# A change to a kernel

A Trainium2 kernel in raw Bass. Each change is traced through the code before it is run; then its result is given, and at the end why.

## The inputs

From the reference program:

~~~python
D_MODEL = 1024
BATCH = 1
SEQ = 256
DEPTH = 2
DEC_BATCH = 8
DEC_SEQ = 8
PAST_LEN = 1024
PAGE_SIZE = 128
HEAD_DIM = 64
N_MIX_HEADS = D_MODEL // HEAD_DIM
POOL_GROUPS = 4
POOL_WINDOWS = (2, 4, 8, 16)
POOL_GRP = HEAD_DIM
POOL_DIM = POOL_GROUPS * POOL_GRP
POOL_PAST = max(POOL_WINDOWS) - 1
ATT_HEADS = (N_MIX_HEADS - POOL_GROUPS) // 2
ATT_DIM = ATT_HEADS * HEAD_DIM
RET_HEADS = N_MIX_HEADS - POOL_GROUPS - ATT_HEADS
RET_DIM = RET_HEADS * HEAD_DIM
MIX_DIM = POOL_DIM + ATT_DIM + RET_DIM
IN_COLS = POOL_DIM + 3 * ATT_DIM + 4 * RET_DIM
MOBA_BLOCK = 256
MOBA_TOPK = 3
Q_BLOCK = 128
RET_CHUNK = 128
D_FF = ((8 * D_MODEL // 3 + 127) // 128) * 128
EPS = 1e-6
kernel_name = "hybrid_pool_moba_retention_step"
_drawn_inputs = setup_inputs
def setup_inputs(seed: int = 0) -> dict:
    key = jax.random.key(seed)
    ks = jax.random.split(key, 20)
    f32 = jnp.float32
    n_pages = PAST_LEN // PAGE_SIZE
    n_pool = (DEC_BATCH * n_pages * 5 + 3) // 4
    def nrm(k, shape, s):
        return jax.random.normal(k, shape, f32) * s
    page_table = jax.random.permutation(ks[6], n_pool)[:DEC_BATCH * n_pages].reshape(DEC_BATCH, n_pages).astype(jnp.int32)
    return {
        "x_prompt": nrm(ks[0], (BATCH, SEQ, D_MODEL), 1.0),
        "x_sample": nrm(ks[1], (DEC_BATCH, DEC_SEQ, D_MODEL), 1.0),
        "cache_k": nrm(ks[2], (DEPTH, n_pool, PAGE_SIZE, ATT_HEADS, HEAD_DIM), 1.0),
        "cache_v": nrm(ks[3], (DEPTH, n_pool, PAGE_SIZE, ATT_HEADS, HEAD_DIM), 1.0),
        "state_pool": nrm(ks[4], (DEPTH, DEC_BATCH, POOL_PAST, POOL_DIM), 1.0),
        "state_ret": nrm(ks[5], (DEPTH, DEC_BATCH, RET_HEADS, HEAD_DIM, HEAD_DIM), 0.1),
        "page_table": page_table,
        "norm_ffn1": 1.0 + nrm(ks[7], (DEPTH, D_MODEL), 0.02),
        "ffn1_w_in": nrm(ks[8], (DEPTH, D_MODEL, 2 * D_FF), D_MODEL ** -0.5),
        "ffn1_w_out": nrm(ks[9], (DEPTH, D_FF, D_MODEL), D_FF ** -0.5),
        "norm_mix": 1.0 + nrm(ks[10], (DEPTH, D_MODEL), 0.02),
        "w_in": nrm(ks[11], (DEPTH, D_MODEL, IN_COLS), D_MODEL ** -0.5),
        "pool_w": nrm(ks[12], (DEPTH, POOL_GROUPS, POOL_GRP, POOL_GRP), POOL_GRP ** -0.5),
        "pool_scale": 1.0 + nrm(ks[13], (DEPTH, POOL_DIM), 0.1),
        "w_out": nrm(ks[14], (DEPTH, MIX_DIM, D_MODEL), MIX_DIM ** -0.5),
        "norm_ffn2": 1.0 + nrm(ks[15], (DEPTH, D_MODEL), 0.02),
        "ffn2_w_in": nrm(ks[16], (DEPTH, D_MODEL, 2 * D_FF), D_MODEL ** -0.5),
        "ffn2_w_out": nrm(ks[17], (DEPTH, D_FF, D_MODEL), D_FF ** -0.5),
        "norm_final": 1.0 + nrm(ks[18], (D_MODEL,), 0.02),
    }
def setup_inputs(seed=0):
    import zlib
    import numpy as np
    out = dict(_drawn_inputs(seed))
    spreads = {}
    factors = {'norm_ffn1': 3.554, 'norm_final': 8.431, 'pool_scale': 4.111, 'norm_ffn2': 8.0}
    for name, (base, spread) in spreads.items():
        noise = np.random.default_rng([zlib.crc32(name.encode()), seed]).standard_normal(out[name].shape)
        drawn = base * np.exp(spread * noise) if base else spread * noise
        out[name] = __import__('jax').numpy.asarray(drawn.astype(out[name].dtype))
    for name, factor in factors.items():
        out[name] = (out[name] * factor).astype(out[name].dtype)
    return out
~~~

## The kernel

This version passes the check below. Parts that the changes do not touch are left out, as marked.

~~~python
from contextlib import ExitStack
import numpy as np
import concourse.bass as bass
from concourse import mybir
F32 = mybir.dt.float32
F32R = mybir.dt.float32r
I32 = mybir.dt.int32
ALU = mybir.AluOpType
ACT = mybir.ActivationFunctionType
AX = mybir.AxisListType.X
P = 128
D = 1024
KT = D // P
DEPTH = 2
SEQ = 256
NB, NT = 8, 8
SMP = NB * NT
TOK = SEQ + SMP
HD = 64
H = 6
HDIM = H * HD
POOL = 256
WINDOWS = (2, 4, 8, 16)
PAST = 15
# ... lines 25 to 28 left out
FF = 2816
# ... lines 30 to 37 left out
ZU, ZQA, ZKA, ZVA, ZQR, ZKR, ZVR, ZG = 0, 2, 5, 8, 11, 14, 17, 20
# ... lines 39 to 42 left out
def constants():
    f = np.float32
    c = {}
    c["ident"] = np.eye(P, dtype=f)
# ... lines 47 to 54 left out
    i = np.arange(SEQ)[None, None, :]
# ... lines 56 to 63 left out
    own = np.full((2 * H * NT, NB // 2, SMP), -BIG)
    for p in range(NB // 2):
# ... lines 66 to 72 left out
    kd[:, 0] = ATT_SCALE * g[None] ** (SEQ - 1 - np.arange(P))[:, None]
# ... lines 74 to 76 left out
    head = 2 * np.arange(3)[None, :] + (np.arange(P) // HD)[:, None]
    c["q_decay"] = (g[head][:, :, None] ** (key_j + 1)[None, None, :]).astype(f)
    c["c_decay"] = (g[head] ** NT).astype(f)
    c["own_b"] = (key_b[:, None] == np.arange(NB)[None, :]).astype(f)
    w = np.array(WINDOWS)[2 * np.arange(2)[None, :] + (np.arange(P) // HD)[:, None]]
    c["inv_cnt"] = (1.0 / np.minimum(w[:, :, None], np.arange(1, SEQ + 1)[None, None, :])).astype(f)
# ... lines 83 to 88 left out
def build(nc, A, C, O):
# ... lines 90 to 94 left out
    with ctx:
        x = sb("x", [P, KT, TOK])
        h_hi = sb("h_hi", [P, KT, TOK], F32R)
        h_lo = sb("h_lo", [P, KT, TOK], F32R)
# ... lines 99 to 101 left out
        rstd = sb("rstd", [P, TOK])
        ssq = sb("ssq", [P, 2, TOK])
        gains = sb("gains", [P, NORMS * KT + 4])
        cst = {n: sb(n, list(C[n].shape)) for n in C}
        ident, head_mean = cst["ident"], cst["head_mean"]
        ones = sb("ones", [P, P])
        eps = sb("eps", [P, 1])
        pages = sb("pages", [1, NB * PAGES], I32)
        wbd = sb("wbd", [P, 2, P])
# ... lines 111 to 115 left out
        tmp = sb("tmp", [P, 2460])
        t_gate = tmp[:, 0:640].rearrange("p (a n) -> p a n", a=2)
        t_up = tmp[:, 640:1280].rearrange("p (a n) -> p a n", a=2)
        t_sil = tmp[:, 1280:1920].rearrange("p (a n) -> p a n", a=2)
# ... lines 120 to 133 left out
        g_hi = at("g_hi", [P, KT, TOK], F32R, zone_at, 0)
        g_lo = at("g_lo", [P, KT, TOK], F32R, zone_at, 10)
        act_hi = at("act_hi", [P, FT, TOK], F32R, arena_at, 0)
        act_lo = at("act_lo", [P, FT, TOK], F32R, arena_at, 27.5)
        z = at("z", [P, ZT, TOK], F32, arena_at, 0)
        vbuf = at("vbuf", [P, 2, PAGES, HDIM], F32, arena_at, 0)
        kr_tok = at("kr_tok", [P, 3, HDIM], F32, arena_at, 28.75)
        vr_tok = at("vr_tok", [P, 3, HDIM], F32, arena_at, 33.25)
        va_tok = at("va_tok", [P, 2, HDIM], F32, arena_at, 37.75)
# ... lines 143 to 146 left out
        pt_p = at("pt_p", [P, 2, 3 * P], F32, arena_at, 54)
# ... lines 148 to 151 left out
        v_bd = [at("v_bd0", [SMP, NB, HD], F32, arena_at, 57), at("v_bd1", [SMP, NB, HD], F32, arena_at, 47.25)]
        att_p = [at("att_p0", [P, 3 * P], F32, arena_at, 59), at("att_p1", [P, 3 * P], F32, zone_at, 17.25)]
        att_s = [at("att_s0", [SMP, SMP], F32, arena_at, 60.5), at("att_s1", [SMP, SMP], F32, zone_at, 18.75)]
        s0 = at("s0", [P, 3, NB, HD], F32, arena_at, 60.75)
        o_sq = at("o_sq", [P, 3, TOK], F32, arena_at, 66.75)
        pre_tok = at("pre_tok", [NB * PAST, POOL], F32, arena_at, 70.5)
        sp_new = at("sp_new", [P, 3, HD], F32, arena_at, 71.5)
        q_dec = at("q_dec", [P, 3, NB, 2, NT], F32, zone_at, 15.75)
        o_past = at("o_past", [P, 3, SMP], F32, zone_at, 19)
# ... lines 161 to 164 left out
        ps = ctx.enter_context(nc.psum_tensor("ps", [P, 8, 512], F32))
# ... lines 166 to 189 left out
        u_out, pre_in = sem("u_out"), sem("pre_in")
        tr_done, tr_act, tr_dve = sem("tr_done"), sem("tr_act"), sem("tr_dve")
        s_done, s_max, s_exp, p_norm = sem("s_done"), sem("s_max"), sem("s_exp"), sem("p_norm")
        pt_done, pt_evac, oa_done, oa_hi = sem("pt_done"), sem("pt_evac"), sem("oa_done"), sem("oa_hi")
        r_done, r_mask, or_done = sem("r_done"), sem("r_mask"), sem("or_done")
# ... lines 195 to 197 left out
        vbd_ok, vbd_used, sp_done = sem("vbd_ok"), sem("vbd_used"), sem("sp_done")
        st_smp, st_prm = sem("st_smp"), sem("st_prm")
        u_ext, pool_d, pool_mm, pool_hi = sem("u_ext"), sem("pool_d"), sem("pool_mm"), sem("pool_hi")
# ... lines 201 to 216 left out
        def y_smp(buf, half, p):
            return buf[HD * half:HD * half + HD, 2:5, bass.ds(p * 16 + SEQ, 16)].rearrange("p f (b q) -> p b f q", b=2)
        def o_smp(half):
            return ps[HD * half:HD * half + HD, 7, 0:192].rearrange("p (b f x) -> p b f x", b=2, f=3)[:, :, :, 8 * half:8 * half + 8]
        def wait_apart(engine, semaphore, value):
            engine.wait_ge(semaphore, value)
            engine.sem_inc(waited, 1)
        block = ctx.enter_context(nc.Block())
        bc2 = lambda ap: ap.unsqueeze(1).to_broadcast([P, 2, TOK])
        @block.sync
        def _(sp_e):
# ... lines 228 to 231 left out
            def ffn_in_first(w, layer, half):
                for slot in range(2):
                    cols = slice(slot * FF, slot * FF + 256)
                    load(w[layer:layer + 1, :, cols].rearrange("a (k p) c -> p (a k) c", p=P), slot, half, 16, 8)
            def ffn_in(w, L, c0, start=0):
                with sp_e.Fori(start, FT // 2) as i:
                    for slot in range(2):
                        cols = bass.ds(i * 256 + slot * FF, 256)
                        load(w[bass.ds(L, 1), :, cols].rearrange("a (k p) c -> p (a k) c", p=P),
# ... lines 241 to 249 left out
            def square(w, L, c0, at_c, slot, cols=256):
                src = w[bass.ds(L, 1), :, at_c].rearrange("a (k p) c -> p (a k) c", p=P)
                load(src, slot, c0, 8 * cols // P, 8)
            sp_e.dma_start(ident[:], C["ident"]).then_inc(x_loaded, 16)
# ... lines 254 to 257 left out
            with sp_e.Fori(0, DEPTH) as L:
# ... lines 259 to 264 left out
                square(A["w_in"], L, half0 + (C_MIX // 2 + 5), slice(2560, 2816), 0)
                square(A["w_in"], L, half0 + (C_MIX // 2 + 5), slice(2816, 2944), 1, cols=P)
                for slot in range(2):
                    square(A["w_out"], L, half0 + C_WO // 2, slice(256 * slot, 256 * slot + 256), slot)
                sp_e.wait_ge(u_out, 2 * L + 2)
                sp_e.dma_start(O["pool_prompt"][bass.ds(L, 1), 0].rearrange("a t c -> (a t) c"),
                               u_tok[P - PAST:P, 0, :]).then_inc(stored_kv, 16)
                sp_e.dma_start(O["pool_sample"][bass.ds(L, 1), :, PAST - NT:PAST, :].rearrange("a b t c -> (a b) t c"),
                               u_tok[0:SMP, 1, :]).then_inc(stored_kv, 16)
                sp_e.dma_start(O["pool_sample"][bass.ds(L, 1), :, 0:PAST - NT, :].rearrange("a b t c -> (a b) t c"),
                               A["state_pool"][bass.ds(L, 1), :, NT:PAST, :].rearrange("a b t c -> (a b) t c")
                               ).then_inc(stored_kv, 16)
                sp_e.wait_ge(tr_act, 9 * L + 9)
                for name, src, own in (("k", ka_tok, ka_tok[0:SMP, 2, :]), ("v", va_tok, v_own[:, :])):
# ... lines 279 to 282 left out
                def load_v(p, first):
                    for bb in range(2):
                        if not first:
                            wait_apart(sp_e, pv_done, L * NB + p * 2 + (bb - 1))
# ... lines 287 to 292 left out
                sp_e.wait_ge(pool_d, L + 1)
# ... lines 294 to 299 left out
                sp_e.wait_ge(st_smp, 3 * L + 3)
# ... lines 301 to 306 left out
                for slot in range(2):
                    square(A["w_out"], L, half0 + (C_WO // 2 + 1), slice(512 + 256 * slot, 768 + 256 * slot), slot)
# ... lines 309 to 322 left out
        def _(pool):
            pool.dma_start(pages[:], A["page_table"].rearrange("b n -> (b n)").unsqueeze(0)).then_inc(loaded, 16)
            pool.memset(wbd[:], 0.0).then_inc(prep, 1)
# ... lines 326 to 345 left out
            for n in C:
                if n != "ident":
                    pool.dma_start(cst[n][:], C[n]).then_inc(loaded, 16)
            with pool.Fori(0, DEPTH) as L:
                add_squares(L * 12 + 4)
                pool.wait_ge(chunk_used, L * C_ALL + (C_MIX + 2))
                for t in range(2):
                    for a in range(2):
                        o = HD * a
                        pool.dma_start(wbd[o:o + HD, t, o:o + HD], A["pool_w"][L, 2 * t + a]).then_inc(aux_loaded, 16)
# ... lines 356 to 359 left out
                pool.dma_start(pre_tok[:], A["state_pool"][L].rearrange("b t c -> (b t) c")).then_inc(aux_loaded, 16)
# ... lines 361 to 364 left out
                es = ext[:, 542:910].rearrange("p (t b n) -> p t b n", t=2, b=NB)
                sums = [(tmp[:, a:a + 542].rearrange("p (t n) -> p t n", t=2),
                         tmp[:, a + 542:a + 910].rearrange("p (t b n) -> p t b n", t=2, b=NB)) for a in (0, 910)]
                dm = tmp[:, 1820:2460].rearrange("p (t n) -> p t n", t=2)
                wait_apart(pool, evac_done, L * G_ALL + (GROUPS0 + G_MIX + 12))
                pool.memset(ep[:, :, 0:PAST], 0.0)
                pool.tensor_copy(ep[:, :, PAST:], z[:, ZU:ZU + 2, 0:SEQ])
                for t in range(2):
                    pool.tensor_copy(es[:, t, :, PAST:], z[:, ZU + t, SEQ:].rearrange("p (b n) -> p b n", b=NB)).then_inc(u_ext, 1)
                wait_apart(pool, pre_in, L + 1)
                src_p, src_s = ep, es
                for n, w in enumerate(WINDOWS):
# ... lines 377 to 379 left out
                    pool.tensor_tensor(dst_p[:, :, w - 1:], src_p[:, :, w - 1:], src_p[:, :, w - 1 - s:PAST + SEQ - s], ALU.add)
                    for t in range(2):
                        pool.tensor_tensor(dst_s[:, t, :, w - 1:], src_s[:, t, :, w - 1:],
                                           src_s[:, t, :, w - 1 - s:PAST + NT - s], ALU.add)
                    pool.drain()
                    o, t = HD * (n % 2), n // 2
                    d_p, d_s = dm[o:o + HD, t, 0:SEQ], dm[o:o + HD, t, SEQ:]
                    pool.tensor_tensor(d_p, dst_p[o:o + HD, t, PAST:], cst["inv_cnt"][o:o + HD, t, :], ALU.mult)
                    d_s3 = d_s.rearrange("p (b n) -> p b n", b=NB)
                    pool.tensor_scalar(d_s3, dst_s[o:o + HD, t, :, PAST:], 1.0 / w, None, ALU.mult)
                    pool.drain()
                    pool.tensor_tensor(d_p, d_p, z[o:o + HD, ZU + t, 0:SEQ], ALU.subtract)
                    ins = pool.tensor_tensor(d_s, d_s, z[o:o + HD, ZU + t, SEQ:], ALU.subtract)
                    src_p, src_s = dst_p, dst_s
                ins.then_inc(pool_d, 1)
                pool.wait_ge(tr_act, 9 * L + 9)
                for h in range(H):
                    if h >= 2:
                        pool.wait_ge(vbd_used, H * L + (h - 1))
                    pool.tensor_tensor(v_bd[h % 2][:], vr_tok[0:SMP, 2, h * HD:h * HD + HD].unsqueeze(1).to_broadcast([SMP, NB, HD]),
                                       cst["own_b"][:].unsqueeze(2).to_broadcast([SMP, NB, HD]), ALU.mult).then_inc(vbd_ok, 1)
# ... lines 401 to 406 left out
        def _(act):
# ... lines 408 to 430 left out
            def root(n):
                act.wait_ge(stat_done, n)
                act.activation(rstd[:], ps[:, 4, 0:TOK], ACT.Sqrt, scale=1.0 / D, bias=eps[:, 0:1]).then_inc(std_done, 1)
# ... lines 434 to 459 left out
            with act.Fori(0, DEPTH) as L:
# ... lines 461 to 470 left out
                def tokens(t):
                    n = P if t < 2 else SMP
                    for kind, bank, dst in ((0, 4, ka_tok[0:n, t, :]),
                                            (1, 5, va_tok[:, t, :] if t < 2 else v_own[:, :]),
                                            (3, 7, vr_tok[0:n, t, :])):
# ... lines 476 to 484 left out
                act.activation(k_own_hi[:], z[:, ZKA:ZKA + 3, SEQ:], ACT.Copy).then_inc(kown_hi_s, 1)
                tokens(2)
                def exp(h):
                    s = h % 2
                    act.wait_ge(s_max, H * L + (h + 1))
# ... lines 490 to 493 left out
                def att_hi(f):
                    act.wait_ge(oa_done, 3 * L + (f + 1))
                    act.activation(h_hi[:, 2 + f, 0:SEQ], ps[:, 4, 0:SEQ], ACT.Copy).then_inc(oa_hi, 1)
                exp(0)
                for h in range(H):
# ... lines 499 to 502 left out
                    act.activation(pt_p[:, s, :], ps[:, 2 + s, 0:384], ACT.Copy).then_inc(pt_evac, 1)
                    if h == 0:
                        hi_split(half0 + C_WO // 2, 1)
                    if s:
                        act.wait_ge(o_gated, 3 * L + (f + 1))
                        act.activation(o_sq[:, f, :], ps[:, 7, 0:TOK], ACT.Square).then_inc(o_sqd, 1)
# ... lines 509 to 512 left out
                for t in range(2):
                    act.wait_ge(pool_mm, 2 * L + (t + 1))
                    act.activation(h_hi[:, t, :], ps[:, (5, 0)[t], 0:TOK], ACT.Copy, scale=gains[:, bass.ds(L * 2 + (NORMS * KT + t), 1)]).then_inc(pool_hi, 1)
                att_hi(2)
                def root_o(f):
                    act.wait_ge(mean_done, 3 * L + (f + 1))
                    act.activation(o_sq[:, f, :], ps[:, (2, 3, 7)[f], 0:TOK], ACT.Sqrt, bias=eps[:, 0:1]).then_inc(o_std, 1)
# ... lines 520 to 547 left out
                def out_evac(p, bb):
                    act.wait_ge(pv_done, L * NB + p * 2 + (bb + 1))
# ... lines 550 to 591 left out
                act.activation(ident_r[:], ident[:], ACT.Copy).then_inc(ident_ok, 1)
# ... lines 593 to 611 left out
        def _(dve):
# ... lines 613 to 626 left out
            def ffn_in(L, c0, g0, f):
                with dve.Fori(0, FT // 2) as i:
# ... lines 629 to 631 left out
                    dve.tensor_tensor(t_gate, ps[:, 0:2, 0:TOK], bc2(rstd[:]), ALU.mult).then_inc(evac_done, 1)
# ... lines 633 to 635 left out
                    dve.tensor_tensor(t_up, ps[:, 2:4, 0:TOK], bc2(rstd[:]), ALU.mult).then_inc(evac_done, 1)
# ... lines 637 to 643 left out
            def add_to_x(L, g, chunks, scale):
                dve.wait_ge(chunk_used, L * C_ALL + (chunks + 2))
                b = 2 * (g % 2)
                dve.scalar_tensor_tensor(out=x[:, 2 * g:2 * g + 2, :], in0=ps[:, b:b + 2, 0:TOK], scalar=scale,
# ... lines 648 to 658 left out
                            gx_pair(h_hi, h_lo, norm, g)
                        if g == 3 and n == 2:
                            lo_split(L * (C_ALL // 2) + (c0 + c) // 2, c % 2)
            dve.memset(ones[:], 1.0).then_inc(prep, 1)
            dve.memset(eps[:], EPS).then_inc(prep, 1)
            dve.memset(ss[:], 0.0).then_inc(prep, 1)
            dve.sem_inc(split_done, 2)
            dve.sem_inc(kt_ok, 3)
            for j in range(4):
                dve.wait_ge(x_tr, j + 1)
                dve.tensor_copy(x[:, 2 * j:2 * j + 2, :], ps[:, 2 * j:2 * j + 2, 0:TOK]).then_inc(evac_done, 1)
                if j == 0:
                    dve.wait_ge(gain_tr, 1)
                    n = 3 * DEPTH * KT
                    dve.tensor_copy(gains[:, 0:n].rearrange("p (l n k) -> p n l k", l=DEPTH, n=3),
                                    ps[:, 0, TOK:TOK + n].rearrange("p (n l k) -> p n l k", l=DEPTH, n=3))
                    dve.tensor_copy(gains[:, n:], ps[:, 0, TOK + n:TOK + NORMS * KT + 4]).then_inc(gain_ok, 1)
                dve.drain()
                if j == 1:
                    lo_split(0, 0)
                if j:
                    gx_pair(h_hi, h_lo, 0, j - 1)
            gx_pair(h_hi, h_lo, 0, 3)
            lo_split(0, 1)
            with dve.Fori(0, DEPTH) as L:
                half0 = L * (C_ALL // 2)
                norm = L * 3
                invert(norm + 1)
                ffn_in(L, C_F1I, G_F1I, L * 2)
                ffn_out(L, C_F1O, norm + 1)
                invert(norm + 2)
                with dve.Fori(0, 5) as i:
                    for slot in range(2):
                        dve.wait_ge(chunk_used, L * C_ALL + i * 2 + (C_MIX + slot + 3))
                        dve.tensor_tensor(z[:, bass.ds(i * 4 + 2 * slot, 2), :], ps[:, 2 * slot:2 * slot + 2, 0:TOK],
                                          bc2(rstd[:]), ALU.mult).then_inc(evac_done, 1)
                        lo_split(half0 + i + (C_MIX // 2 + 1), slot)
                dve.wait_ge(loaded, 16 * len(C))
                def k_tokens(t):
                    n = P if t < 2 else SMP
                    dve.wait_ge(tr_done, 12 * L + (4 * t + 3))
                    dve.tensor_tensor(kr_tok[0:n, t, :].rearrange("p (h d) -> p h d", h=H),
                                      ps[0:n, 6, 0:HDIM].rearrange("p (h d) -> p h d", h=H),
                                      cst["k_decay"][0:n, t, :].unsqueeze(2).to_broadcast([n, H, HD]), ALU.mult).then_inc(tr_dve, 1)
                dve.memset(q_dec[:], 0.0)
                dve.drain()
                for a in range(2):
                    o = HD * a
                    for f in range(3):
                        ins = dve.tensor_tensor(q_dec[o:o + HD, f, :, 1 - a, :],
                                                z[o:o + HD, ZQR + f, SEQ:].rearrange("p (b t) -> p b t", b=NB),
                                                cst["q_decay"][o:o + HD, f, :].rearrange("p (b t) -> p b t", b=NB), ALU.mult)
                ins.then_inc(q_dec_ok, 1)
                dve.wait_ge(chunk_used, L * C_ALL + (C_MIX + 13))
                dve.tensor_tensor(z[:, 20:22, :], ps[:, 0:2, 0:TOK], bc2(rstd[:]), ALU.mult).then_inc(evac_done, 1)
                dve.wait_ge(past_done, L + 1)
                for a in range(2):
                    o = HD * a
                    ins = dve.tensor_copy(o_past[o:o + HD, :, :].rearrange("p f (b t) -> p f b t", b=NB),
                                          ps[o:o + HD, 2, 0:384].rearrange("p (f b a t) -> p f b a t", f=3, b=NB, a=2)[:, :, :, 1 - a, :])
                ins.then_inc(past_ok, 1)
                lo_split(half0 + (C_WO // 2), 0)
                k_tokens(0)
                dve.wait_ge(chunk_used, L * C_ALL + (C_MIX + 14))
                dve.tensor_tensor(z[:, 22, :], ps[:, 2, 0:TOK], rstd[:], ALU.mult).then_inc(evac_done, 1)
                dve.drain()
                es = ext[:, 542:910].rearrange("p (t b n) -> p t b n", t=2, b=NB)
                k_tokens(1)
                dve.wait_ge(pre_tr, L + 1)
                for t in range(2):
                    ins = dve.tensor_copy(es[:, t, :, 0:PAST], ps[:, 1, 120 * t:120 * t + 120].rearrange("p (b n) -> p b n", b=NB))
                ins.then_inc(pre_in, 1)
                dve.tensor_copy(q_smp[:], z[:, ZQA:ZQA + 3, SEQ:])
                dve.wait_ge(kown_hi_s, L + 1)
                dve.tensor_tensor(k_own_lo[:], z[:, ZKA:ZKA + 3, SEQ:], k_own_hi[:].bitcast(F32), ALU.subtract).then_inc(kown_ok, 1)
                k_tokens(2)
                def smax(h):
                    s = h % 2
                    dve.wait_ge(s_done, H * L + (h + 1))
                    if h >= 2:
                        dve.wait_ge(pt_done, H * L + (h - 1))
                    dve.scalar_tensor_tensor(out=s_p[:, s, :], in0=cst["dist_p"][:], scalar=-SLOPES[h] / ATT_SCALE,
                                             in1=ps[:, s, 0:384], op0=ALU.mult, op1=ALU.add)
                    dve.drain()
                    dve.tensor_reduce(st[:, 8:9], s_p[:, s, 0:256], AX, ALU.max)
                    dve.tensor_reduce(st[:, 9:10], s_p[:, s, 256:384], AX, ALU.max)
                    dve.drain()
                    dve.tensor_scalar(st[:, 2 * s:2 * s + 2], st[:, 8:10], -ATT_SCALE, None, ALU.mult).then_inc(s_max, 1)
                def decay_mask(h):
                    dve.wait_ge(r_done, H * L + (h + 1))
                    p, s = att_p[h % 2], att_s[h % 2]
                    dve.tensor_tensor(p[:, 0:256], ps[:, 5, 0:256], cst["decay_p"][:, h, :], ALU.mult)
                    dve.tensor_tensor(p[:, 256:384], ps[:, 5, 256:384], cst["decay_p"][:, h, 0:P], ALU.mult)
                    dve.tensor_tensor(s[:], ps[0:SMP, 5, 384:448], cst["decay_s"][:, h, :], ALU.mult).then_inc(r_mask, 1)
                def normalise(h):
                    s = h % 2
                    dve.wait_ge(s_exp, H * L + (h + 1))
                    dve.reciprocal(st[:, 12:14], st[:, 4 + 2 * s:6 + 2 * s])
                    dve.drain()
                    dve.tensor_scalar(s_p[:, s, 0:256], s_p[:, s, 0:256], st[:, 12:13], None, ALU.mult)
                    dve.tensor_scalar(s_p[:, s, 256:384], s_p[:, s, 256:384], st[:, 13:14], None, ALU.mult).then_inc(p_norm, 1)
                def gate(f):
                    dve.wait_ge(or_done, 3 * L + (f + 1))
                    dve.tensor_tensor(z[:, ZG + f, :], ps[:, 7, 0:TOK], z[:, ZG + f, :], ALU.mult).then_inc(o_gated, 1)
                def att_lo(f):
                    dve.wait_ge(oa_hi, 3 * L + (f + 1))
                    dve.tensor_tensor(h_lo[:, 2 + f, 0:SEQ], ps[:, 4, 0:SEQ], h_hi[:, 2 + f, 0:SEQ].bitcast(F32),
                                      ALU.subtract).then_inc(y_ready, 1)
                def new_state(f):
                    dve.wait_ge(vbd_used, H * L + (2 * f + 2))
                    dve.scalar_tensor_tensor(out=s0[:, f, :, :].rearrange("p b v -> p (b v)"),
                                             in0=s0[:, f, :, :].rearrange("p b v -> p (b v)"), scalar=cst["c_decay"][:, f:f + 1],
                                             in1=ps[:, 6, :], op0=ALU.mult, op1=ALU.add).then_inc(st_smp, 1)
                smax(0)
                decay_mask(0)
                for h in range(H):
                    f = h // 2
                    normalise(h)
                    if h + 1 < H:
                        dve.drain()
                        smax(h + 1)
                        decay_mask(h + 1)
                    if h == 1:
                        lo_split(half0 + (C_WO // 2), 1)
                    if h == 0:
                        dve.wait_ge(g_silu, L + 1)
                    if h % 2:
                        gate(f)
                        if f:
                            new_state(f - 1)
                    elif f:
                        att_lo(f - 1)
                for t in range(2):
                    dve.wait_ge(pool_hi, 2 * L + (t + 1))
                    dve.scalar_tensor_tensor(out=h_lo[:, t, :], in0=ps[:, (5, 0)[t], 0:TOK],
                                             scalar=gains[:, bass.ds(L * 2 + (NORMS * KT + t), 1)],
                                             in1=h_hi[:, t, :].bitcast(F32), op0=ALU.mult, op1=ALU.subtract).then_inc(y_ready, 1)
                att_lo(2)
                new_state(2)
                def or_norm(f):
                    dve.wait_ge(o_std, 3 * L + (f + 1))
# ... lines 800 to 822 left out
                def soft_in(p):
                    R = slice(0, 96)
# ... lines 825 to 914 left out
        def _(pe):
            def products(slot, nk, cols, k0, k_all, hi, lo, bank, ready=None):
                for a in range(cols):
                    for kk in range(nk):
# ... lines 919 to 921 left out
                        w = slice((kk * cols + a) * P, (kk * cols + a + 1) * P)
                        out = ps[:, bank + a, 0:TOK]
# ... lines 924 to 931 left out
            def sum_squares(n):
                pe.wait_ge(ssq_done, n * 4)
                pe.matmul(ps[:, 4, 0:TOK], ones[:], ssq[:, 0, :], start=True, stop=False)
                pe.matmul(ps[:, 4, 0:TOK], ones[:], ssq[:, 1, :], start=False, stop=True).then_inc(stat_done, 1)
            def square_group(L, half, g, slot, hi, lo, ready, cols=2):
                chunk_split(half, slot)
                banks_free(L, g)
                products(slot, KT, cols, 0, KT, hi, lo, 2 * slot, ready)
# ... lines 940 to 948 left out
                        square_group(L, half + i, i * 2 + (g0 + slot), slot, hi, lo, None)
            def ffn_out(L, c0, g0, f):
                with pe.Fori(0, 2) as i:
                    for g in range(2):
                        for n, (a, b) in enumerate(OUT_K):
                            c = 3 * g + n
                            chunk_split(L * (C_ALL // 2) + i * 3 + (c0 + c) // 2, c % 2)
                            pe.wait_ge(act_ready, f * (FT // 2) + (b + 1) // 2)
                            if n == 0:
                                banks_free(L, i * 2 + (g0 + g))
                            products(c % 2, b - a, 2, a, FT, act_hi, act_lo, 2 * g)
            for s, n in ((chunk_used, 2), (sc_done, 2), (pt2_done, 1)):
                pe.sem_inc(s, n)
            pe.wait_ge(x_loaded, 16 * 4)
            for j in range(4):
                for a in range(2):
                    k = 2 * j + a
                    for t in range(3):
                        n = P if t < 2 else SMP
                        ins = pe.transpose(ps[:, k, t * P:t * P + n], x_tok[0:n, t, k * P:k * P + P], ident[0:n, 0:n])
                ins.then_inc(x_tr, 1)
                if j == 1:
                    pe.wait_ge(gain_loaded, 16 * GAIN_LOADS)
                    pe.wait_ge(evac_done, 1)
                    pe.transpose(ps[:, 0, TOK:TOK + NORMS * KT + 4], g_rows[:], ident[0:NORMS * KT + 4, 0:NORMS * KT + 4]).then_inc(gain_tr, 1)
            pe.wait_ge(prep, 6)
            with pe.Fori(0, DEPTH) as L:
                half0 = L * (C_ALL // 2)
                norm = L * 3
                ffn_in(L, C_F1I, G_F1I, norm, h_hi, h_lo)
                ffn_out(L, C_F1O, G_F1O, L * 2)
                square_group(L, half0 + C_MIX // 2, G_MIX, 0, h_hi, h_lo, gx(norm + 1))
                sum_squares(norm + 2)
                square_group(L, half0 + C_MIX // 2, G_MIX + 1, 1, h_hi, h_lo, None)
                with pe.Fori(1, 5) as i:
                    for slot in range(2):
                        square_group(L, half0 + i + C_MIX // 2, i * 2 + (G_MIX + slot), slot, h_hi, h_lo, None)
                square_group(L, half0 + (C_MIX // 2 + 5), G_MIX + 10, 0, h_hi, h_lo, None)
                def tokens(t):
                    n = P if t < 2 else SMP
                    if t:
                        wait_apart(pe, tr_act, 9 * L + 3 * t)
                        wait_apart(pe, tr_dve, 3 * L + t)
                    for kind, zt in enumerate((ZKA, ZVA, ZKR, ZVR)):
                        for f in range(3):
                            ins = pe.transpose(ps[0:n, 4 + kind, P * f:P * f + P], z[:, zt + f, P * t:P * t + n], ident[:])
                        ins.then_inc(tr_done, 1)
                pe.wait_ge(evac_done, L * G_ALL + (GROUPS0 + G_MIX + 10))
                pe.wait_ge(aux_loaded, L * (16 * AUX_LOADS) + 16 * AUX_LOADS)
                pe.wait_ge(q_dec_ok, L + 1)
                for f in range(3):
                    q = q_dec[:, f, :, :, :].rearrange("p b a t -> p (b a t)")
                    pe.matmul(ps[HD:P, 2, P * f:P * f + NT], s0[:, f, 0, :], q[:, 0:NT], start=True, stop=True)
                    for b in range(NB - 1):
                        c = 2 * NT * b + NT
                        pe.matmul(ps[:, 2, P * f + c:P * f + c + 2 * NT], s0[:, f, b:b + 2, :].rearrange("p b v -> p (b v)"),
                                  q[:, c:c + 2 * NT], start=True, stop=True)
                    ins = pe.matmul(ps[0:HD, 2, P * f + P - NT:P * f + P], s0[:, f, NB - 1, :], q[:, P - NT:P], start=True, stop=True)
                ins.then_inc(past_done, 1)
                for t in range(2):
                    pe.transpose(ps[:, 3, P * t:P * t + P], z[:, ZU + t, P:2 * P], ident[:])
                for t in range(2):
                    ins = pe.transpose(ps[0:SMP, 3, POOL + P * t:POOL + P * t + P], z[:, ZU + t, SEQ:], ident[:])
                ins.then_inc(u_tr, 1)
                tokens(0)
                pe.wait_ge(past_ok, L + 1)
                square_group(L, half0 + (C_MIX // 2 + 5), G_MIX + 11, 1, h_hi, h_lo, None, cols=1)
                tokens(1)
                pe.wait_ge(evac_done, L * G_ALL + (GROUPS0 + G_MIX + 12))
                for t in range(2):
# ... lines 1019 to 1056 stand in the diff
                    if h >= 2:
                        pe.wait_ge(pt_evac, H * L + (h - 1))
# ... lines 1059 to 1109 stand in the diff
                        pe.wait_ge(kt_ok, L * 48 + p * 12 + (3 * i + f + 1))
                        for j in range(4):
                            ins = pe.transpose(ps[:, 4 + f, P * j:P * j + P], kbuf[:, i % 2, j, P * f:P * f + P], ident[:])
                        ins.then_inc(kt_tr, 1)
                def key_scores(p, i):
                    bb, c = i // 2, i % 2
                    pe.wait_ge(kt_ok, L * 48 + p * 12 + (3 * i + 6))
                    for f in range(3):
                        q = slice(144 * f + 48 * bb, 144 * f + 48 * bb + 96)
                        out = ps[0:96, c, :]
                        pe.matmul(out, q_hi[:, q], kt_hi[:, i % 2, f, :], start=(bb == 0 and f == 0), stop=False)
                        pe.matmul(out, q_hi[:, q], kt_lo[:, i % 2, f, :], start=False, stop=False)
                        ins = pe.matmul(out, q_lo[:, q], kt_hi[:, i % 2, f, :], start=False, stop=(bb == 1 and f == 2))
                    ins.then_inc(sc_done, 1)
                def own_scores():
                    for bb in range(2):
                        for f in range(3):
                            q = slice(144 * f + 48 * bb, 144 * f + 48 * bb + 96)
                            out = ps[0:96, 2, 0:SMP]
                            pe.matmul(out, q_hi[:, q], k_own_hi[:, f, :], start=(bb == 0 and f == 0), stop=False)
                            pe.matmul(out, q_hi[:, q], k_own_lo[:, f, :], start=False, stop=False)
                            ins = pe.matmul(out, q_lo[:, q], k_own_hi[:, f, :], start=False, stop=(bb == 1 and f == 2))
                    ins.then_inc(own_done, 1)
                def transpose_probs(p):
                    pe.wait_ge(sm_ok, L * 4 + p + 1)
                    for j in range(5):
                        ins = pe.transpose(ps[:, 3, 96 * j:96 * j + 96], sp[:, P * j:P * j + P], ident[0:96, 0:96])
                    ins.then_inc(pt2_done, 1)
                    for j in range(5, 8):
                        pe.transpose(ps[:, 2, 96 * (j - 5):96 * (j - 4)], sp[:, P * j:P * j + P], ident[0:96, 0:96])
                    pe.transpose(ps[0:SMP, 2, 288:384], sp[:, PAST_LEN:], ident[0:96, 0:96]).then_inc(pt2_done, 1)
                def smp_out(p, bb, first):
                    if bb == 0:
                        pe.wait_ge(pt2_evac, L * 8 + p * 2 + 2)
                        if not first:
                            pe.wait_ge(y_ready, 12 * L + p + 8)
                    pe.wait_ge(v_landed[bb], L * 512 + p * 128 + 128)
                    for j in range(PAGES + 1):
                        for f in range(3):
                            rows = P if j < PAGES else SMP
                            c = 96 * j + 48 * bb + 16 * f
                            v = vbuf[:, bb, j, P * f:P * f + P] if j < PAGES else v_own[:, P * f:P * f + P]
                            ins = pe.matmul(ps[32 * f:32 * f + 32, (7, 3)[bb], 0:P], pt_s[0:rows, c:c + 32], v,
                                            start=(j == 0), stop=(j == PAGES))
                    ins.then_inc(pv_done, 1)
                def transpose_out(p):
                    for bb in range(2):
                        wait_apart(pe, o_evac, L * NB + p * 2 + (bb + 1))
                        ins = pe.transpose(ps[:, 7, 96 * bb:96 * bb + 96], o_tok[:, bb, :], ident[0:96, 0:96])
                    ins.then_inc(ot_done, 1)
                def body(p, n):
                    transpose_k(p, 0)
                    if n >= 2:
                        smp_out(p - 2, 1, False)
                    transpose_k(p, 1)
                    if n == 0:
                        mean_squares()
                    pe.wait_ge(qp_ok, L * 4 + p + 1)
                    if n >= 1:
                        pe.wait_ge(sm_in, L * 4 + p)
                    key_scores(p, 0)
                    if n >= 2:
                        transpose_out(p - 2)
                    if n == 0:
                        key_scores(p, 1)
                    transpose_k(p, 2)
                    if n:
# ... lines 1177 to 1187 left out
                def mean_squares():
                    pe.wait_ge(o_sqd, 3 * L + 3)
                    pe.wait_ge(pt_evac, H * L + H)
                    pe.wait_ge(st_prm, L + 1)
                    for f in range(3):
                        pe.matmul(ps[:, (2, 3, 7)[f], 0:TOK], head_mean[:], o_sq[:, f, :], start=True, stop=True).then_inc(mean_done, 1)
                pe.wait_ge(st_smp, 3 * L + 3)
# ... lines 1195 to 1200 left out
                def out_part(slot, ks, first):
                    for a in range(2):
                        for k in ks:
                            w = slice((k * 2 + a) * P, (k * 2 + a + 1) * P)
                            out = ps[:, 2 * slot + a, 0:TOK]
# ... lines 1206 to 1251 left out
_OUTS = [("y_prompt", (1, SEQ, D)), ("y_sample", (NB, NT, D)),
         ("k_prompt", (DEPTH, 1, SEQ, H, HD)), ("v_prompt", (DEPTH, 1, SEQ, H, HD)),
         ("pool_prompt", (DEPTH, 1, PAST, POOL)), ("ret_prompt", (DEPTH, 1, H, HD, HD)),
         ("k_sample", (DEPTH, NB, NT, H, HD)), ("v_sample", (DEPTH, NB, NT, H, HD)),
         ("pool_sample", (DEPTH, NB, PAST, POOL)), ("ret_sample", (DEPTH, NB, H, HD, HD))]
def kernel(**inputs):
# ... lines 1258 to 1272 left out
    return tuple(r.results[0]["out_" + name] for name, _ in _OUTS)
~~~

## The check

Each version is built for the chip and then run in the instruction-level simulator with its race detector on. The run must end, and the outputs must be finite and agree with the reference within bounds. A version can fail by a data race, a semaphore race, a deadlock, NaN or inf, wrong values, a read of memory that it has not written, or a refusal by the build. The simulator fills memory that was never written with NaN and refuses most reads of bytes that still belong to an earlier tile.

## Change 1, to the kernel above

~~~diff
--- before.py
+++ after.py
@@ -1019,38 +1019,45 @@
                     ins = pe.transpose(ps[:, 1, 120 * t:120 * t + 120], pre_tok[:, P * t:P * t + P], ident[0:120, 0:120])
                 ins.then_inc(pre_tr, 1)
                 tokens(2)
-                def scores(h):
-                    f, o, s = h // 2, HD * (h % 2), h % 2
-                    if h >= 2:
-                        wait_apart(pe, s_max, H * L + (h - 1))
-                    q, k = z[o:o + HD, ZQA + f, :], z[o:o + HD, ZKA + f, :]
-                    pe.matmul(ps[:, s, 0:256], q[:, P:2 * P], k[:, 0:SEQ], start=True, stop=True)
-                    pe.matmul(ps[:, s, 256:384], q[:, 0:P], k[:, 0:P], start=True, stop=True).then_inc(s_done, 1)
+                def head(h):
+                    return h // 2, slice(HD * (h % 2), HD * (h % 2) + HD), slice(h * HD, h * HD + HD)
+                def scores(f):
+                    if f:
+                        wait_apart(pe, s_max, H * L + 2 * f)
+                    for part, q, k in ((slice(0, 256), slice(P, 2 * P), slice(0, SEQ)), (slice(256, 384), slice(0, P), slice(0, P))):
+                        for h in (2 * f, 2 * f + 1):
+                            r = head(h)[1]
+                            ins = pe.matmul(ps[:, h % 2, part], z[r, ZQA + f, q], z[r, ZKA + f, k], start=True, stop=True)
+                            if part.start:
+                                ins.then_inc(s_done, 1)
                 def ret_scores(h):
-                    f, o = h // 2, HD * (h % 2)
+                    f, r, c = head(h)
                     if h:
                         wait_apart(pe, r_mask, H * L + h)
-                    q, k = z[o:o + HD, ZQR + f, :], z[o:o + HD, ZKR + f, :]
+                    q, k = z[r, ZQR + f, :], z[r, ZKR + f, :]
                     pe.matmul(ps[:, 5, 0:256], k[:, 0:P], q[:, 0:SEQ], start=True, stop=True)
                     pe.matmul(ps[:, 5, 256:384], k[:, P:2 * P], q[:, P:2 * P], start=True, stop=True)
                     pe.matmul(ps[0:SMP, 5, 384:448], k[:, SEQ:], q[:, SEQ:], start=True, stop=True).then_inc(r_done, 1)
-                def ret_out(h):
-                    f, o, c = h // 2, HD * (h % 2), slice(h * HD, h * HD + HD)
-                    pe.wait_ge(r_mask, H * L + (h + 1))
-                    if h % 2 == 0 and f:
+                def ret_out(f):
+                    pe.wait_ge(r_mask, H * L + (2 * f + 2))
+                    if f:
                         pe.wait_ge(o_sqd, 3 * L + f)
+                    heads = [(h % 2,) + head(h)[1:] for h in (2 * f, 2 * f + 1)]
                     for t in range(2):
-                        ins = pe.matmul(ps[o:o + HD, 7, TOK + HD * f:TOK + HD * f + HD], kr_tok[:, t, c], vr_tok[:, t, c],
-                                        start=(t == 0), stop=(t == 1))
-                    if h == H - 1:
+                        for s, r, c in heads:
+                            ins = pe.matmul(ps[r, 7, TOK + HD * f:TOK + HD * f + HD], kr_tok[:, t, c], vr_tok[:, t, c],
+                                            start=(t == 0), stop=(t == 1))
+                    if f == 2:
                         ins.then_inc(sp_done, 1)
-                    probs = att_p[h % 2]
-                    pe.matmul(ps[o:o + HD, 7, 0:256], vr_tok[:, 0, c], probs[:, 0:256], start=True, stop=False)
-                    pe.matmul(ps[o:o + HD, 7, 128:256], vr_tok[:, 1, c], probs[:, 256:384], start=False, stop=True)
-                    pe.matmul(ps[o:o + HD, 7, 256:320], ident[:, o:o + HD], o_past[:, f, :], start=True, stop=False)
-                    ins = pe.matmul(ps[o:o + HD, 7, 256:320], vr_tok[0:SMP, 2, c], att_s[h % 2][:], start=False, stop=True)
-                    if h % 2:
-                        ins.then_inc(or_done, 1)
+                    for s, r, c in heads:
+                        pe.matmul(ps[r, 7, 0:256], vr_tok[:, 0, c], att_p[s][:, 0:256], start=True, stop=False)
+                    for s, r, c in heads:
+                        pe.matmul(ps[r, 7, 128:256], vr_tok[:, 1, c], att_p[s][:, 256:384], start=False, stop=True)
+                    for s, r, c in heads:
+                        pe.matmul(ps[r, 7, 256:320], ident[:, r], o_past[:, f, :], start=True, stop=False)
+                    for s, r, c in heads:
+                        ins = pe.matmul(ps[r, 7, 256:320], vr_tok[0:SMP, 2, c], att_s[s][:], start=False, stop=True)
+                    ins.then_inc(or_done, 1)
                 def transpose_p(h):
                     s = h % 2
                     pe.wait_ge(p_norm, H * L + (h + 1))
@@ -1059,51 +1066,50 @@
                     for n, c in enumerate((256, 0, 128)):
                         ins = pe.transpose(ps[:, 2 + s, P * n:P * n + P], s_p[:, s, c:c + P], ident[:])
                     ins.then_inc(pt_done, 1)
-                def att_out(h):
-                    f, o, s, c = h // 2, HD * (h % 2), h % 2, slice(h * HD, h * HD + HD)
-                    pe.wait_ge(pt_evac, H * L + (h + 1))
-                    if s == 0 and f:
+                def att_out(f):
+                    pe.wait_ge(pt_evac, H * L + (2 * f + 2))
+                    if f:
                         pe.wait_ge(y_ready, 12 * L + f)
-                    pe.matmul(ps[o:o + HD, 4, 0:256], va_tok[:, 0, c], pt_p[:, s, 0:256], start=True, stop=False)
-                    ins = pe.matmul(ps[o:o + HD, 4, 128:256], va_tok[:, 1, c], pt_p[:, s, 256:384], start=False, stop=True)
-                    if s:
-                        ins.then_inc(oa_done, 1)
+                    for t, cols, p_cols in ((0, slice(0, 256), slice(0, 256)), (1, slice(128, 256), slice(256, 384))):
+                        for h in (2 * f, 2 * f + 1):
+                            _, r, c = head(h)
+                            ins = pe.matmul(ps[r, 4, cols], va_tok[:, t, c], pt_p[:, h % 2, p_cols], start=(t == 0), stop=(t == 1))
+                    ins.then_inc(oa_done, 1)
+                def smp_state(f):
+                    wait_apart(pe, vbd_ok, H * L + (2 * f + 2))
+                    if f:
+                        wait_apart(pe, st_smp, 3 * L + f)
+                    for h in (2 * f, 2 * f + 1):
+                        _, r, c = head(h)
+                        pe.matmul(ps[r, 6, :], kr_tok[0:SMP, 2, c], v_bd[h % 2][:].rearrange("p b v -> p (b v)"),
+                                  start=True, stop=True).then_inc(vbd_used, 1)
                 scores(0)
                 pe.wait_ge(tr_act, 9 * L + 9)
                 pe.wait_ge(tr_dve, 3 * L + 3)
                 pe.wait_ge(u_out, 2 * L + 2)
                 pe.wait_ge(pre_in, L + 1)
                 ret_scores(0)
-                def smp_state(h):
-                    f, o, c = h // 2, HD * (h % 2), slice(h * HD, h * HD + HD)
-                    wait_apart(pe, vbd_ok, H * L + (h + 1))
-                    if h % 2 == 0 and f:
-                        wait_apart(pe, st_smp, 3 * L + f)
-                    pe.matmul(ps[o:o + HD, 6, :], kr_tok[0:SMP, 2, c], v_bd[h % 2][:].rearrange("p b v -> p (b v)"),
-                              start=True, stop=True).then_inc(vbd_used, 1)
-                for h in range(H):
-                    if h + 1 < H:
-                        scores(h + 1)
-                        ret_scores(h + 1)
-                    ret_out(h)
-                    if h < H - 1:
-                        transpose_p(h)
-                    if h > 1:
-                        smp_state(h - 2)
-                    if h:
-                        att_out(h - 1)
-                    if h == H - 1:
-                        transpose_p(h)
-                    if h == H - 1:
-                        pe.wait_ge(pool_d, L + 1)
-                        pe.wait_ge(s_max, H * L + (H - 1))
-                        pe.wait_ge(r_mask, H * L + H)
-                        for t in range(2):
-                            pe.matmul(ps[:, (5, 0)[t], 0:TOK], wbd[:, t, :], tmp[:, 1820 + TOK * t:1820 + TOK * t + TOK],
-                                      start=True, stop=True).then_inc(pool_mm, 1)
-                smp_state(H - 2)
-                smp_state(H - 1)
-                att_out(H - 1)
+                for f in range(3):
+                    ret_scores(2 * f + 1)
+                    if f:
+                        att_out(f - 1)
+                    transpose_p(2 * f)
+                    if f < 2:
+                        scores(f + 1)
+                    ret_out(f)
+                    if f < 2:
+                        ret_scores(2 * f + 2)
+                    if f:
+                        smp_state(f - 1)
+                    transpose_p(2 * f + 1)
+                pe.wait_ge(pool_d, L + 1)
+                pe.wait_ge(s_max, H * L + (H - 1))
+                pe.wait_ge(r_mask, H * L + H)
+                for t in range(2):
+                    pe.matmul(ps[:, (5, 0)[t], 0:TOK], wbd[:, t, :], tmp[:, 1820 + TOK * t:1820 + TOK * t + TOK],
+                              start=True, stop=True).then_inc(pool_mm, 1)
+                smp_state(2)
+                att_out(2)
                 def transpose_k(p, i):
                     pe.wait_ge(k_landed[i % 2], L * 512 + p * 128 + 64 * (i // 2 + 1))
                     for f in range(3):
~~~

### Trace

1. The hunks, in order.
   - `scores(h)` becomes `scores(f)`: both heads of a pair go to banks 0 and 1, with one wait on `s_max`.
   - `ret_scores` is only renamed inside (bank 5, `r_mask`, `r_done`).
   - `ret_out(f)` interleaves two heads in bank 7 (`r_mask`, `o_sqd`, `sp_done`, `or_done`).
   - `att_out(f)` interleaves two heads in bank 4 (`pt_evac`, `y_ready`, `oa_done`).
   - `smp_state(f)` takes two heads in bank 6 (`vbd_ok`, `st_smp`, `vbd_used`).
   - The loop over six heads becomes a loop over three pairs. The pool matmuls (banks 5 and 0) now precede the last `smp_state` and `att_out`.

2. Counts in `scores(f)`. `if part.start:` is false for `slice(0, 256)` and true for `slice(256, 384)`, so each head increments `s_done` once, after both its parts: 2, 4, 6 per layer. `smax(h)` wants h+1. For f=1 the wait is `s_max` at 6L+2, so both earlier heads have been read from banks 0 and 1; for f=2 it is 6L+4. Between pairs the banks are covered.

3. Row tiles in `scores`. Head 0 takes rows 0-63 and head 1 rows 64-127, so two row tiles may run together. The Trainium skill's PSUM page forbids different row tiles in one bank at once. The targets are `ps[:, h % 2, part]`, banks 0 and 1, one row tile in each. That question closes.

4. Accumulation groups in bank 7. Do the interleaved `start=True` matmuls clear each other's bits? Head 2f writes partitions 0-63 and head 2f+1 partitions 64-127, which are different quadrants. The PSUM page limits the clear to the bank times the quadrants written. Within one half the order is state t=0, t=1, then 0:256 with start, 128:256 accumulating, then 256:320 with start and its accumulate. Each group ends before the next clear in its half. The operands all start at partition 0 (`kr_tok[:, t, c]`, `vr_tok[0:SMP, 2, c]`, `ident[:, r]`), so no second row tile enters. Bank 4 in `att_out` has the same shape: t=0 for both halves, then t=1 for both.

5. Deadlock, first pair. PE runs `scores(0)` (`s_done` 2), `ret_scores(0)` (`r_done` 1), `ret_scores(1)` after `r_mask` 1, `transpose_p(0)` after `p_norm` 1, `scores(1)` after `s_max` 2, `ret_out(0)` after `r_mask` 2, `ret_scores(2)`, `transpose_p(1)` after `p_norm` 2. DVE runs smax 0, mask 0, normalise 0, smax 1, mask 1 (`r_done` 2), normalise 1, smax 2 (`s_done` 3, `pt_done` 1), mask 2 (`r_done` 3), `gate(0)` (`or_done` 1). No printed wait points backwards.

6. Middle pair. `ret_scores(3)` needs `r_mask` 3; `att_out(0)` needs `pt_evac` 2; `transpose_p(2)` needs `p_norm` 3; `scores(2)` needs `s_max` 4, which smax 3 gives after `pt_done` 2. `ret_out(1)` needs `r_mask` 4 and `o_sqd` 1. `smp_state(0)` needs `vbd_ok` 2, which the Pool engine supplies without any PE wait for h=0 and 1. `new_state(0)` then has `vbd_used` 2.

7. Last pair and tail. `att_out(1)` needs `pt_evac` 4 and `y_ready` 12L+1 from `att_lo(0)`; `ret_out(2)` needs `r_mask` 6 and `o_sqd` 2; `smp_state(1)` needs `vbd_ok` 4 and `st_smp` 1 from `new_state(0)`. The pool matmuls wait on `s_max` 5 (head 4 out of bank 0) and `r_mask` 6 (bank 5 read). `smp_state(2)` needs `st_smp` 2, which `new_state(1)` gives after `vbd_used` 4; `att_out(2)` needs `y_ready` 12L+2 from `att_lo(1)`. Parts of ACT's order are left out (lines 499-502), yet the printed waits show no cycle.

8. What stands in front of `scores(0)`? The removed code wrote only bank 0 there. Head 1, which owns bank 1, ran inside the loop, after `pe.wait_ge(pre_in, L + 1)`. The new `scores(0)` writes `ps[:, 1, 0:256]` and `ps[:, 1, 256:384]`, and `pre_in` is still awaited only after it. Who else uses bank 1 here? PE's transposes `ps[:, 1, 120 * t:120 * t + 120]` put `pre_tok` into columns 0-239 and raise `pre_tr`. DVE then runs `dve.wait_ge(pre_tr, L + 1)` and copies `ps[:, 1, 120 * t:120 * t + 120]` into `es`, raising `pre_in`.

9. Can another wait order that DVE read before head 1's write? Between the transposes and `scores(0)` PE executes only `tokens(2)`, with `wait_apart(pe, tr_act, 9 * L + 6)` and `wait_apart(pe, tr_dve, 3 * L + 2)`. The second `tr_dve` increment of the layer comes from `k_tokens(1)`. On DVE that call stands directly before `dve.wait_ge(pre_tr, L + 1)`, so it precedes the copies and proves nothing about them. `tr_act` 9L+6 is ACT's evacuation of token tiles 0 and 1, unrelated to `pre_in`. The earlier `evac_done` wait at `G_MIX + 12` covers the evacuation of `z[:, 22, :]`, also before the copies. `scores(0)` has no wait of its own, because `if f:` is false.

10. Consequence at L=0. After `pre_tr` becomes 1, DVE reads bank 1 columns 0-239 on all partitions. PE runs the `tokens(2)` transposes and then head 1's matmul over columns 0-255 of the same bank, with nothing from DVE in between. The two touch the same bytes, and no semaphore joins them. The PSUM page says a TensorE write and a VectorE read in one bank and quadrant at once is a collision that the hardware does not arbitrate. If the write lands first, `es` would also receive scores in place of the pooled past. The missing order holds in both layers and on every schedule, whatever the timing.

11. Bank 0 for head 0 in the same call: its previous readers (the `z[:, 20:22, :]` evacuation) finish before `evac_done` reaches the awaited count, so only head 1's bank is exposed.

12. Weighing: the semaphore chain completes, the groups keep to separate quadrants, and in `scores` the row tiles keep to separate banks. The one fault is head 1's early write to bank 1 ahead of the `pre_in` wait, unordered against DVE's reads there. The forecast is that the race detector reports this PSUM conflict before any value is compared.

Verdict before the run: it fails with a data race (chance of passing: 4 in 100).

### Result

The version failed with a data race.

~~~text
PsumBankConflict: PSUM bank conflict (core 0): PE WRITE(ps) and the earlier DVE READ(ps) both use PSUM bank 1, partitions 0-31, and nothing orders them: the earlier instruction is DVE instruction #147 and engine PE is only synchronized with DVE instructions through #145.
Prior Instruction I-3343 : DVE TensorCopy out=[dt.float32@ext_66_set+726:[[912, 128], [23, 8], [1, 15]]] in=[dt.float32@ps_set+632:[[4096, 128], [1, 120]]]  update:S[pre_in]++1
Current Instruction I-5315 :  PE Matmult out=[dt.float32@ps_set+512:[[4096, 128], [1, 256]]] in=[dt.float32@z_59_set+472640:[[7360, 64], [1, 256]], dt.float32@z_59_set+471808:[[7360, 64], [1, 128]]] start_tensor_calc=True stop_tensor_calc=True tile_size=(64, 128) tile_position=(64, 0) 
~~~

## Trying a fix

Steps 8 to 10 already found it. The matmul I-5315, writing `ps_set+512`, is head 1 of `scores(0)`; I-3343, DVE #147, is the second `es` copy, whose `pre_in` increment PE has not awaited, hence its knowledge ending at #145. Awaiting `pre_in` before `scores(0)` supplies the order.

~~~diff
--- before.py
+++ after.py
@@ -1084,9 +1084,9 @@
                         pe.matmul(ps[r, 6, :], kr_tok[0:SMP, 2, c], v_bd[h % 2][:].rearrange("p b v -> p (b v)"),
                                   start=True, stop=True).then_inc(vbd_used, 1)
+                pe.wait_ge(pre_in, L + 1)
                 scores(0)
                 pe.wait_ge(tr_act, 9 * L + 9)
                 pe.wait_ge(tr_dve, 3 * L + 3)
                 pe.wait_ge(u_out, 2 * L + 2)
-                pe.wait_ge(pre_in, L + 1)
                 ret_scores(0)
                 for f in range(3):
~~~

`pre_in` comes from the last DVE copy out of bank 1, so both copies precede head 1's write. DVE reaches it after `k_tokens(1)` and `pre_tr`, both fed by PE work issued before `scores(0)`, so no cycle arises and no count changes. The buffers `pt_p`, `att_p`, `s_p` and `v_bd` keep their reuse order under the pair loop. What remains is a second fault hidden by the first, likely in ACT's left-out lines. Chance of passing: 86 in 100.

The patched version passed the check.

The check passed, so the run confirms that awaiting `pre_in` before `scores(0)` closes the race in the simulator; the patched version was not run on a chip. The patch cures the fault and keeps the pairing. It gives up one overlap: head 0's matmuls, which write only bank 0, now also wait for the `es` copies out of bank 1. The second fault that the forecast allowed for did not appear.

## Why change 1 failed

The deciding rule comes from the code: `pre_in` is the increment that follows both copies, and a wait met by `k_tokens(1)` on the same engine says nothing of work after it.

The Trainium skill's PSUM page states that a TensorE write against a VectorE read in one bank and quadrant is not arbitrated and mostly gives the reader wrong data, so on a chip `es` could be wrong whenever the two overlap (not run).

The trace in hindsight. The forecast before the first run was right. Steps 8 and 9 decided it.

Step 1 is wrong that the pool matmuls "now" precede the last `smp_state` and `att_out`: they stood ahead of `smp_state(H - 2)`, `smp_state(H - 1)` and `att_out(H - 1)` before the change too. What moved behind them is head 4's part of `att_out`. The verdict does not rest on this.

Step 7's deadlock check rested partly on ACT's left-out lines. The patched version keeps the same order of PE's matmuls and transposes and ended, which settles it for the simulator.

To carry over. When a regrouping hoists a PSUM write into an earlier call, list the last reader of each newly reached bank on each other engine and find a wait ahead of the write that can be met only after this reader has finished; a wait on an earlier increment from the same engine does not cover it.
